# A change to a kernel

A Trainium2 kernel in Tile. Each change is traced through the code before it is run; then its result is given, and at the end why.

## The inputs

From the reference program:

~~~python
D_MODEL = 2048
BATCH = 1
SEQ = 256
DEPTH = 1
GRID_W = 64
GM_GROUPS = 8
GM_HEAD = 128
GM_WIDTH = GM_GROUPS * GM_HEAD
CHUNK = 128
NA_HEADS = 16
NA_HEAD_DIM = 64
NA_WIDTH = NA_HEADS * NA_HEAD_DIM
NA_KR = 8
NA_KC = 16
N_BRANCH = 2
IN_COLS = 2 * GM_WIDTH + 3 * NA_WIDTH + N_BRANCH * D_MODEL
D_FF = 5504
CONV_W = 3
RMS_EPS = 1e-6
LN_EPS = 1e-5
NEG_INF = -1e30
kernel_name = "hybrid_gmlp_natten_convffn_encoder"
_drawn_inputs = setup_inputs
def setup_inputs(seed: int = 0) -> dict:
    key = jax.random.key(seed)
    ks = jax.random.split(key, 17)
    f32 = jnp.float32
    n = lambda k, s: jax.random.normal(k, s, f32)
    return {
        "x": n(ks[0], (BATCH, SEQ, D_MODEL)),
        "norm_mix": 1.0 + 0.1 * n(ks[1], (DEPTH, D_MODEL)),
        "w_in": n(ks[2], (DEPTH, D_MODEL, IN_COLS)) * D_MODEL ** -0.5,
        "gm_ln_g": 1.0 + 0.1 * n(ks[3], (DEPTH, GM_WIDTH)),
        "gm_ln_b": 0.01 * n(ks[4], (DEPTH, GM_WIDTH)),
        "gm_w_s": n(ks[5], (DEPTH, GM_GROUPS, CHUNK, CHUNK)) * CHUNK ** -0.5,
        "gm_b_s": 1.0 + 0.1 * n(ks[6], (DEPTH, GM_GROUPS, CHUNK)),
        "na_rpb": 0.5 * n(ks[7], (DEPTH, NA_HEADS, 2 * NA_KR - 1, 2 * NA_KC - 1)),
        "w_branch": n(ks[8], (DEPTH, GM_WIDTH + NA_WIDTH, D_MODEL)) * GM_WIDTH ** -0.5,
        "w_out": n(ks[9], (DEPTH, D_MODEL, D_MODEL)) * D_MODEL ** -0.5,
        "norm_ffn": 1.0 + 0.1 * n(ks[10], (DEPTH, D_MODEL)),
        "w_up": n(ks[11], (DEPTH, D_MODEL, 2 * D_FF)) * D_MODEL ** -0.5,
        "conv_k": n(ks[12], (DEPTH, CONV_W, 2 * D_FF)) * CONV_W ** -0.5,
        "conv_b": 0.01 * n(ks[13], (DEPTH, 2 * D_FF)),
        "w_down": n(ks[14], (DEPTH, D_FF, D_MODEL)) * D_FF ** -0.5,
        "norm_final": 1.0 + 0.1 * n(ks[15], (D_MODEL,)),
    }
def setup_inputs(seed=0):
    import zlib
    import numpy as np
    out = dict(_drawn_inputs(seed))
    spreads = {}
    factors = {'gm_ln_b': 8.0, 'conv_b': 8.0}
    for name, (base, spread) in spreads.items():
        noise = np.random.default_rng([zlib.crc32(name.encode()), seed]).standard_normal(out[name].shape)
        drawn = base * np.exp(spread * noise) if base else spread * noise
        out[name] = __import__('jax').numpy.asarray(drawn.astype(out[name].dtype))
    for name, factor in factors.items():
        out[name] = (out[name] * factor).astype(out[name].dtype)
    return out
~~~

## The kernel

This version passes the check below. Parts that the changes do not touch are left out, as marked.

~~~python
from contextlib import ExitStack
import concourse.bass as bass
import concourse.tile as tile
from concourse import mybir
from concourse._compat import with_exitstack
from concourse.masks import make_identity
F32 = mybir.dt.float32
F32R = mybir.dt.float32r
AF = mybir.ActivationFunctionType
OP = mybir.AluOpType
AX = mybir.AxisListType
PSUM = bass.MemoryType.PSUM
T = 256
D = 2048
NT = T // 128
KD = D // 128
GMW = 1024
GMG = 8
HEADS = 16
NAW = 1024
DFF = 5504
NF = DFF // 128
IN_COLS = 2 * GMW + 3 * NAW + 2 * D
U0, V0, Q0, K0, VA0, GA0, GB0 = 0, 1024, 2048, 3072, 4096, 5120, 7168
RPB_R, RPB_C = 15, 31
NEG = -1e30
ROWS = T // 64
NBLK = 4
WIN = 32
WIN0 = (0, 8, 24, 32)
UNION = 40
HPG = 4
RUN = (ROWS - 1) * RPB_C + WIN
RMS_EPS = 1e-6
LN_EPS = 1e-5
LOAD_AHEAD = 5
SPLIT_AHEAD = 3
WAKE = (9, 8)
@with_exitstack
def trunk_kernel(ctx, tc, x, norm_mix, w_in, ln_g, ln_b, w_s, b_s, rpb, w_branch, w_out,
                 norm_ffn, w_up, conv_k, conv_b, w_down, norm_final, out):
    nc = tc.nc
    ctx.enter_context(tc.manual_schedule())
    def pool(name, side="left", bufs=1, space=None):
        kw = {} if space is None else {"space": space}
        st = ExitStack()
        p = st.enter_context(tc.tile_pool(name=name, bufs=bufs, side=side, reuse_waits="tile", **kw))
        return p, st
    def keep(name, side="left", bufs=1, space=None):
        p, st = pool(name, side, bufs, space)
        ctx.push(st)
        return p
    psum = keep("psum", bufs=8, space=PSUM)
    const = keep("const")
    wpool = keep("weights")
    tmp = keep("tmp")
    hpool = keep("hT")
    ypool, y_st = pool("yT", "right")
    junk = tmp.tile([128, 512], F32, name="junk")
    def bank():
        return psum.tile([128, 512], F32, name="bank")
    pieces = []
    def plan(src, row0, nk, blocks):
        first = len(pieces)
        for k in range(0, nk, 2):
            pieces.append((src, row0 + k * 128, min(2, nk - k), blocks))
        return first
    raw, split_t = {}, {}
    n_loaded = [0]
    n_split = [0]
    first = {}
    def load_to(n):
        while n_loaded[0] < min(n, len(pieces)):
            i = n_loaded[0]
            n_loaded[0] += 1
            if i in preload:
                for f in preload[i]:
                    f()
            src, r0, kn, (c0, cn, nb, cs) = pieces[i]
            w = wpool.tile([128, 2, 512], F32, name="wraw", bufs=LOAD_AHEAD)
            ld = src.shape[-1]
            if i == 0:
                for k in range(kn):
                    if k:
                        load_x(256, 256)
                    nc.sync.dma_start(w[:, k, :cn], src[r0 + k * 128:r0 + (k + 1) * 128, c0:c0 + cn])
            elif nb == 1:
                nc.sync.dma_start(
                    w[:, :kn, :cn],
                    bass.AP(tensor=src.tensor, offset=src.offset + r0 * ld + c0,
                            ap=[[ld, 128], [128 * ld, kn], [1, cn]]))
            else:
                for b in range(nb):
                    nc.sync.dma_start(
                        w[:, :kn, b * cn:(b + 1) * cn],
                        bass.AP(tensor=src.tensor, offset=src.offset + r0 * ld + c0 + b * cs,
                                ap=[[ld, 128], [128 * ld, kn], [1, cn]]))
            raw[i] = w
    def split_to(n):
        while n_split[0] < min(n, len(pieces)):
            i = n_split[0]
            n_split[0] += 1
            src, r0, kn, (c0, cn, nb, cs) = pieces[i]
            w = raw.pop(i)
            h = wpool.tile([128, 2, 512], F32R, name="whi", bufs=SPLIT_AHEAD + 1)
            l = wpool.tile([128, 2, 512], F32R, name="wlo", bufs=SPLIT_AHEAD + 1)
            m = cn * nb
            def part(k):
                nc.scalar.activation(h[:, k, :m], w[:, k, :m], AF.Copy)
                nc.vector.tensor_sub(l[:, k, :m], w[:, k, :m], h[:, k, :m].bitcast(F32))
            if i:
                part(slice(0, kn))
            else:
                part(slice(0, 1))
                first["rest"] = lambda: part(slice(1, 2))
            split_t[i] = (h, l)
    tasks = {}
    preload = {}
    def at(i, f):
        tasks.setdefault(i, []).append(f)
    cur = [0]
    midway = {}
    def run_tasks(i):
        while tasks.get(i):
            tasks[i].pop(0)()
    def begin(i):
        cur[0] = i
        load_to(i + LOAD_AHEAD)
        if i == 0:
            gm_turn()
            split_to(1)
        if i < 5:
            run_tasks(i)
            split_to(i + 2 if i < 4 else i + SPLIT_AHEAD + 1)
        else:
            split_to(i + SPLIT_AHEAD + 1)
            run_tasks(i)
    def natural(src, row0, nk, c0, cn, acts, done):
        n0 = plan(src, row0, nk, (c0, cn, 1, 0))
        return ("nat", n0, nk, cn, acts, done)
    def stationary(src, row0, nk, c0, cn, nb, cs, acts, done):
        n0 = plan(src, row0, nk, (c0, cn, nb, cs))
        return ("ws", n0, nk, cn * nb, acts, done)
    def spread_products(g, ps, i, h, l):
        kind, n0, nk, m, acts, done = g
        k0 = 2 * (i - n0)
        def high(k):
            for b, p in enumerate(ps):
                nc.tensor.matmul(p, h[:, k - k0, b * 128:(b + 1) * 128], acts(k), start=k == 0, stop=k == nk - 1)
        def low(k):
            for b, p in enumerate(ps):
                nc.tensor.matmul(p[:, :T], l[:, k - k0, b * 128:(b + 1) * 128], acts(k)[:, 0, :],
                                 start=False, stop=False)
        for k in range(k0, min(k0 + 2, nk)):
            for f in (high, low) if k < nk - 1 else (low, high):
                f(k)
    def products(g, ps, i, b, h, l):
        kind, n0, nk, m, acts, done = g
        k0 = 2 * (i - n0)
        for kk in range(min(2, nk - k0)):
            k = k0 + kk
            a = acts(k)
            st, sp = k == 0, k == nk - 1
            p = ps[b][:, :m]
            xh = a[:, 0, b * 128:(b + 1) * 128]
            xl = a[:, 1, b * 128:(b + 1) * 128]
            nc.tensor.matmul(p, xh, h[:, kk, :m], start=st, stop=False)
            nc.tensor.matmul(p, xl, h[:, kk, :m], start=False, stop=False)
            nc.tensor.matmul(p, xh, l[:, kk, :m], start=False, stop=sp)
    def run_group(g, by_block=0):
        kind, n0, nk, m, acts, done = g
        nblk = NT if kind == "nat" else m // 128
        n1 = n0 + (nk + 1) // 2
        ps = None
        for i in range(n0, n1 - by_block):
            begin(i)
            h, l = split_t.pop(i)
            if ps is None:
                ps = [bank() for _ in range(nblk)]
            if kind == "ws":
                spread_products(g, ps, i, h, l)
                continue
            for b in range(nblk):
                if b == 1 and i in midway:
                    midway.pop(i)()
                products(g, ps, i, b, h, l)
        if not by_block:
            done(ps, n1)
            return
        for b in range(nblk):
            for i in range(n1 - by_block, n1):
                if b == 0:
                    begin(i)
                products(g, ps, i, b, *split_t[i])
            done(ps, b)
    def finish_tasks():
        i = cur[0] + 1
        while any(tasks.values()):
            run_tasks(i)
            i += 1
    ident = const.tile([128, 128], F32)
    make_identity(nc, ident)
    xin, xin_st = pool("xin")
    xs = xin.tile([128, NT, D], F32)
    def load_x(c0, n):
        nc.sync.dma_start(xs[:, :, c0:c0 + n],
                          bass.AP(tensor=x.tensor, offset=x.offset + c0, ap=[[D, 128], [128 * D, NT], [1, n]]))
    def rows(src, off, n):
        return bass.AP(tensor=src.tensor, offset=src.offset + off, ap=[[128, n], [1, 128]])
    def vec_T(name, src, off, n, dst, queue=None):
        t = xin.tile([n, 128], F32, name=name)
        def load():
            (queue or nc.sync).dma_start(t, rows(src, off, n))
        def go():
            p = bank()
            nc.tensor.transpose(p[:, :n], t, ident[:n, :n])
            nc.vector.tensor_copy(dst, p[:, :n])
        return load, go
    gmix = const.tile([128, KD], F32)
    gffn = const.tile([128, KD], F32)
    ck = const.tile([128, 4, 2 * NF], F32)
    gm_load, gm_turn = vec_T("gm_rows", norm_mix, 0, KD, gmix, nc.scalar)
    gm_load()
    ws_raw = xin.tile([128, GMG, 128], F32)
    def load_ws():
        nc.sync.dma_start(ws_raw, bass.AP(tensor=w_s.tensor, offset=w_s.offset,
                                          ap=[[128, 128], [128 * 128, GMG], [1, 128]]))
    one = const.tile([128, 1], F32)
    nc.vector.memset(one, 1.0)
    def sqrt_ready():
        nc.scalar.activation(one, one, AF.Sqrt)
    sqrt_ready()
    wake = bank()
    def keep_awake(n):
        for _ in range(n):
            nc.tensor.transpose(wake[:, :128], ident, ident)
    keep_awake(WAKE[0])
    late = [vec_T("gf_rows", norm_ffn, 0, KD, gffn)]
    for j in range(3):
        late.append(vec_T(f"ck_rows{j}", conv_k, j * 2 * DFF, 2 * NF, ck[:, j, :]))
    late.append(vec_T("cb_rows", conv_b, 0, 2 * NF, ck[:, 3, :]))
    def rstd(name, ssum, n, eps):
        w = ssum.shape[-1]
        a = const.tile([128, w], F32, name=name + "_a")
        r = const.tile([128, w], F32, name=name + "_r")
        s = const.tile([128, w], F32, name=name + "_s")
        nc.vector.tensor_scalar(a, ssum, 1.0 / n, float(eps), op0=OP.mult, op1=OP.add)
        nc.scalar.activation(s, a, AF.Sqrt)
        nc.vector.reciprocal(r, s)
        nc.vector.tensor_mul(s, r, r)
        nc.vector.tensor_mul(s, s, a)
        nc.vector.tensor_scalar(s, s, -0.5, 1.5, op0=OP.mult, op1=OP.add)
        nc.vector.tensor_mul(r, r, s)
        return r
    def bcast_cols(name, r):
        rb = const.tile([128, T], F32, name=name)
        p = bank()
        for t in range(NT):
            nc.tensor.matmul(p[:, t * 128:(t + 1) * 128], r[:, t:t + 1].to_broadcast([128, 128]), ident,
                             start=True, stop=True)
        nc.scalar.activation(rb, p[:, :T], AF.Copy)
        return rb
    def split_pair(p, dsts, gs):
        for kk in range(2):
            nc.scalar.activation(dsts[kk][:, 0, :], p[:, kk * T:(kk + 1) * T], AF.Copy,
                                 scale=1.0 if gs is None else gs[:, kk:kk + 1])
        for kk in range(2):
            hi, lo, v = dsts[kk][:, 0, :].bitcast(F32), dsts[kk][:, 1, :], p[:, kk * T:(kk + 1) * T]
            if gs is None:
                nc.vector.tensor_sub(lo, v, hi)
            else:
                nc.vector.scalar_tensor_tensor(lo, v, gs[:, kk:kk + 1], hi, op0=OP.mult, op1=OP.subtract)
    def split_plain(p, dst):
        nc.scalar.activation(dst[:, 0, :], p, AF.Copy)
        nc.vector.tensor_sub(dst[:, 1, :], p, dst[:, 0, :].bitcast(F32))
    xT = [hpool.tile([128, 2, T], F32R, name=f"h{k}") for k in range(KD)]
    def x_chunk(c):
        p = bank()
        for kk in range(2):
            k = c * 2 + kk
            for t in range(NT):
                nc.tensor.transpose(p[:, kk * T + t * 128:kk * T + (t + 1) * 128],
                                    xs[:, t, k * 128:(k + 1) * 128], ident)
        split_pair(p, xT[2 * c:2 * c + 2], gmix[:, 2 * c:2 * c + 2])
    yT = [ypool.tile([128, 2, T], F32R, name=f"y{k}") for k in range(KD)]
    groups = []
    st1 = {}
    gm_pool = {}
    def ev_vg(j):
        def done(ps, i):
            if j == 0:
                at(i + 2, lambda: gelu_v(ps, i))
            else:
                gelu_v(ps, i)
        def gelu_v(ps, i):
            G = gm_pool["p"]
            if j == 0:
                gm_pool["v"] = [G.tile([128, GMW], F32, name=f"vg{t}") for t in range(NT)]
                gm_pool["sum"] = const.tile([128, NT, 2], F32, name="vsum")
            for t in range(NT):
                nc.scalar.activation(gm_pool["v"][t][:, j * 512:(j + 1) * 512], ps[t], AF.Gelu_apprx_tanh,
                                     scale=st1["r"][:, t:t + 1], accum_out=gm_pool["sum"][:, t, j:j + 1])
            if j == 1:
                at(i + 1, ln_stats)
        return done
    def ln_stats():
        i = cur[0]
        mu = const.tile([128, NT], F32, name="mu")
        nm = const.tile([128, NT], F32, name="nmu")
        s2 = const.tile([128, NT], F32, name="vs2")
        s4 = const.tile([128, NT, 2], F32, name="vs4")
        nr = const.tile([128, NT], F32, name="nmr")
# ... lines 313 to 316 left out
        def squares(t):
            for c in range(2):
                nc.scalar.activation(junk, gm_pool["v"][t][:, c * 512:(c + 1) * 512], AF.Square,
                                     bias=nm[:, t:t + 1], accum_out=s4[:, t, c:c + 1])
        def scale():
            nc.vector.tensor_add(s2, s4[:, :, 0], s4[:, :, 1])
            box["r"] = rstd("ln", s2, GMW, LN_EPS)
            nc.vector.tensor_mul(nr, nm, box["r"])
        def normal(t):
            v = gm_pool["v"][t]
            nc.scalar.activation(v, v, AF.Identity, scale=box["r"][:, t:t + 1], bias=nr[:, t:t + 1])
        def affine(t):
            v = gm_pool["v"][t]
            nc.vector.tensor_mul(v, v, gm_pool["g"])
            nc.vector.tensor_add(v, v, gm_pool["b"])
# ... lines 332 to 337 left out
    def ev_u(j):
        def done(ps, i):
            G = gm_pool["p"]
            if j == 0:
                gm_pool["u"] = [G.tile([128, T], F32, name=f"u{b}") for b in range(8)]
            us = combine(ps)
            for b in range(4):
                nc.vector.tensor_mul(us[b], us[b], st1["rb"])
            def act():
                for b in range(4):
                    nc.scalar.activation(gm_pool["u"][j * 4 + b], us[b], AF.Gelu_apprx_tanh)
            at(i + 1, act)
            for b in range(4):
                at(i + 3 + b, lambda g=j * 4 + b: mix(g))
        return done
    def combine(ps):
        outs = []
        bs = []
        for p in ps:
            t = tmp.tile([128, T], F32, name="tb", bufs=3)
            nc.scalar.activation(t, p[:, T:], AF.Copy)
            a = tmp.tile([128, T], F32, name="ta", bufs=6)
# ... lines 360 to 362 left out
    def mix(g):
# ... lines 364 to 367 left out
        y = gm_pool["p"].tile([128, T], F32, name="ya", bufs=1)
# ... lines 369 to 373 left out
    def ev_va(j):
        def done(ps, i):
            A = at_pool["p"]
            va = A.tile([128, NT, 512], F32, name="va", bufs=1)
            for t in range(NT):
                nc.scalar.activation(va[:, t, :], ps[t], AF.Copy, scale=st1["r"][:, t:t + 1])
            def windows(r):
                for b in range(NBLK):
                    c0 = (r % 2) * 64 + WIN0[b]
                    nc.gpsimd.dma_start(at_pool["v"][r * WIN:(r + 1) * WIN, b, j * 512:(j + 1) * 512],
                                        va[c0:c0 + WIN, r // 2, :])
            for r in range(ROWS):
                at(i + 1 + r // 2, lambda r=r: windows(r))
        return done
    def in_blocks(t):
        return t.rearrange("p (r b c) -> p b c r", r=ROWS, b=NBLK)[:, :, ::-1, ::-1]
    def packed(t):
        return t.rearrange("p (b c r) -> p b c r", b=NBLK, r=ROWS)
    def ev_qk(j):
        def done(ps, i):
            a = combine(ps)
            rows_of = (slice(0, 64), slice(64, 128))
            def spread(b):
                A = at_pool["p"]
                q, k, hp = a[b], a[2 + b], 2 * j + b
                KL = at_pool["kl"]
                nc.vector.tensor_mul(q, q, st1["rb"])
                nc.vector.tensor_mul(k, k, st1["rb"])
                Q, K = [], []
                for s in range(2):
                    own, oth = rows_of[s], rows_of[1 - s]
                    qs = A.tile([128, T], F32R, name=f"qs{s}")
                    ks = A.tile([128, T], F32R, name=f"ks{s}")
                    nc.scalar.activation(packed(qs[own]), in_blocks(q[own]), AF.Copy)
                    nc.scalar.activation(ks[own], k[own], AF.Copy)
                    nc.scalar.activation(ks[oth], k[own], AF.Copy)
                    nc.vector.tensor_sub(packed(qs[oth]), in_blocks(q[own]), packed(qs[own]).bitcast(F32))
                    nc.vector.tensor_sub(KL[s][own], k[own], ks[own].bitcast(F32))
                    Q.append(qs)
                    K.append(ks)
                at_pool["qk", hp] = (Q, K, KL)
            for b in range(2):
                at(i + 7 * b, lambda b=b: spread(b))
                attend(2 * j + b, i + 3 + 7 * b)
        return done
    def bias_start(i, g):
        A = at_pool["p"]
        runs = []
        def load(b, r):
            t, half = divmod(b, 2)
            if b % 2 == 0 and r == 0:
                runs.append(A.tile([128, HPG, 128], F32, name=f"run{t}"))
            nc.gpsimd.dma_start(
                runs[t][half * 64 + r:half * 64 + 64:ROWS, :, :RUN],
                bass.AP(tensor=rpb.tensor,
                        offset=rpb.offset + (g * HPG * RPB_R + ROWS + r) * RPB_C + WIN0[b] - 16 * b,
                        ap=[[1, 16], [RPB_R * RPB_C, HPG], [1, RUN]]))
        def keep_window(b):
# ... lines 432 to 437 left out
            if b == NBLK - 1:
                sides = sides[::-1]
            def select(dst, src, n, side):
                sign, base, k0, k1 = side
                nc.gpsimd.affine_select(out=dst[:, :, k0:k1], in_=src[:, :, k0:k1] if src is dst else src,
# ... lines 443 to 451 left out
        def mask(t):
            if t == 0:
                at_pool["bias", g] = A.tile([128, NT, HPG, 128], F32, name="bias")
            for b in (2 * t, 2 * t + 1):
                keep_window(b)
# ... lines 457 to 460 left out
    def attend(hp, i):
        A = at_pool["p"]
        box = {}
        def scores():
            Q, K, KL = at_pool.pop(("qk", hp))
# ... lines 466 to 473 left out
            sc = A.tile([128, 2, NT, 128], F32, name="sc", bufs=2)
# ... lines 475 to 483 left out
            mx = const.tile([128, 2, NT], F32, name="mx", bufs=2)
            sm = const.tile([128, 2, NT], F32, name="sm", bufs=2)
# ... lines 486 to 496 left out
        def weigh():
            sc, sm = box["p"], box["sm"]
            for s in range(2):
                for t in range(NT):
                    nc.vector.tensor_scalar(sc[:, s, t, :], sc[:, s, t, :], sm[:, s, t:t + 1], None, op0=OP.mult)
        def turn():
            sc = box["p"]
            pT = A.tile([128, 2, NT, 128], F32, name="pT", bufs=1)
# ... lines 505 to 529 left out
    mg = {}
    def ev_gate(br, j):
        def done(ps, i):
            g = mg["p"].tile([128, NT, 512], F32, name=f"g{br}", bufs=2)
            for t in range(NT):
                nc.scalar.activation(g[:, t, :], ps[t], AF.Sigmoid, scale=st1["r"][:, t:t + 1])
            mg[br, j] = g
        return done
    def ev_branch(br, j):
        def done(ps, i):
            g = mg[br, j]
            for t in range(NT):
                nc.vector.tensor_mul(g[:, t, :], ps[t], g[:, t, :])
            if br == 1:
                for t in range(NT):
                    nc.vector.tensor_add(g[:, t, :], g[:, t, :], mg[0, j][:, t, :])
                at(i + 2, lambda: turn_m(j))
        return done
    def turn_m(j):
        if j == 0:
            mg["mp"], mg["m_st"] = pool("mT", "left")
            mg["mT"] = [mg["mp"].tile([128, 2, T], F32R, name=f"m{k}") for k in range(KD)]
# ... lines 552 to 561 left out
    rs = {}
    def load_xr(j):
        xr = rs["p"].tile([128, NT, 512], F32, name="xr", bufs=2)
        nc.gpsimd.dma_start(xr, bass.AP(tensor=x.tensor, offset=x.offset + j * 512,
                                        ap=[[D, 128], [128 * D, NT], [1, 512]]))
        rs["xr", j] = xr
    def ev_out(j):
        def done(ps, i):
            x2, xr = rs["x2"], rs["xr", j]
            for t in range(NT):
                nc.vector.tensor_add(x2[:, t, j * 512:(j + 1) * 512], ps[t], xr[:, t, :])
            if j < 2:
                load_xr(j + 2)
            at(i + 2, lambda: turn_x2(j))
            for t in range(NT):
                nc.scalar.activation(junk, x2[:, t, j * 512:(j + 1) * 512], AF.Square,
                                     accum_out=rs["ss"][:, t, j:j + 1])
            if j == 3:
                at(i + 2, norm2)
        return done
    def norm2():
        s = const.tile([128, NT], F32, name="ss2")
        nc.vector.tensor_reduce(s, rs["ss"], axis=AX.X, op=OP.add)
        r = rstd("n2", s, D, RMS_EPS)
        at(cur[0] + 3, lambda: rs.__setitem__("rb", bcast_cols("rb2", r)))
    def turn_x2(j):
        x2 = rs["x2"]
        for k2 in range(2):
# ... lines 590 to 596 left out
            for kk in range(2):
                rs["h", k + kk] = hpool.tile([128, 2, T], F32R, name=f"h{k + kk}")
            split_pair(p, (rs["h", k], rs["h", k + 1]), gffn[:, k:k + 2])
    ff = {}
    def ev_up(f0, nb):
        def done(ps, i):
            n = nb
            a = []
            for p in ps:
                t = tmp.tile([128, T], F32, name="tb", bufs=3)
                nc.scalar.activation(t, p[:, T:], AF.Copy)
                u = tmp.tile([128, T], F32, name="ta", bufs=6)
                nc.vector.tensor_add(u, p[:, :T], t)
                a.append(u)
            def conv(b):
                c = []
                for u, ch in ((a[b], f0 + b), (a[n + b], NF + f0 + b)):
                    nc.vector.tensor_mul(u, u, rs["rb"])
                    v = ff["p"].tile([128, T], F32, name="tc", bufs=4)
                    nc.scalar.activation(v, u, AF.Identity, scale=ck[:, 1, ch:ch + 1], bias=ck[:, 3, ch:ch + 1])
                    c.append((u, v, ch))
                for u, v, ch in c:
                    nc.vector.scalar_tensor_tensor(v[:, 1:], u[:, :T - 1], ck[:, 0, ch:ch + 1], v[:, 1:],
                                                   op0=OP.mult, op1=OP.add)
                    nc.vector.scalar_tensor_tensor(v[:, :T - 1], u[:, 1:], ck[:, 2, ch:ch + 1], v[:, :T - 1],
                                                   op0=OP.mult, op1=OP.add)
                at(cur[0] + 1, lambda: gate(b, c[0][1], c[1][1]))
            def gate(b, g, v):
                nc.scalar.activation(g, g, AF.Silu)
                nc.vector.tensor_mul(g, g, v)
                at(cur[0] + 1, lambda: split_plain(g, ff["a"][f0 + b]))
            at(i + 1, lambda: conv(0))
            if n > 1:
                at(i + (5 if f0 + 3 == NF else 3), lambda: conv(1))
        return done
    fin = {}
    def add_down(ps, t, j):
        x2 = rs["x2"]
        c = slice(j * 512, (j + 1) * 512)
        nc.vector.tensor_add(x2[:, t, c], ps[t], x2[:, t, c])
        nc.scalar.activation(junk, x2[:, t, c], AF.Square, accum_out=fin["ss"][:, t, j:j + 1])
    def ev_down(j):
        def done(ps, i):
            for t in range(NT):
                add_down(ps, t, j)
            x2 = rs["x2"]
            for t in range(NT):
                c = slice(j * 512, (j + 1) * 512)
                nc.vector.tensor_mul(x2[:, t, c], x2[:, t, c], fin["g", j])
            if j < 2:
                fin["load"]()
        return done
    def finish_start():
        fin["part"] = const.tile([128, NT], F32, name="part")
        nc.vector.tensor_reduce(fin["part"], fin["ss"][:, :, 0:3], axis=AX.X, op=OP.add)
        nc.vector.tensor_scalar(fin["part"], fin["part"], 1.0 / D, RMS_EPS, op0=OP.mult, op1=OP.add)
    def finish(ps, t):
# ... lines 654 to 656 left out
        y = hpool.tile([128, 512], F32, name=f"h{t}")
        nc.vector.tensor_mul(y, x2[:, t, last], fin["g", 3])
        a, r, q, e = (const.tile([128, 1], F32, name=f"{n}3{t}") for n in "arqe")
        nc.vector.tensor_scalar(a, fin["ss"][:, t, 3:4], 1.0 / D, fin["part"][:, t:t + 1], op0=OP.mult, op1=OP.add)
        nc.scalar.activation(q, a, AF.Sqrt)
        nc.vector.reciprocal(r, q)
        nc.vector.scalar_tensor_tensor(e, r, r, a, op0=OP.mult, op1=OP.mult)
        nc.vector.tensor_scalar(e, e, -0.5, 1.5, op0=OP.mult, op1=OP.add)
        both = const.tile([128, 1], F32, name=f"b3{t}")
        for n, (c0, c1) in enumerate(((0, 256), (256, 768), (768, 1280), (1280, 1536), (1536, 2048))):
            v = x2[:, t, c0:c1]
            u = y if c1 == D else v
            if n == 2:
                nc.scalar.activation(v, u, AF.Copy, scale=both)
            else:
                nc.vector.tensor_scalar(v, u, r, e, op0=OP.mult, op1=OP.mult)
            if n == 0:
                nc.vector.tensor_mul(both, r, e)
        for n, (c0, c1) in enumerate(((0, 256), (256, 768), (1280, 1536), (768, 1280), (1536, 2048))):
            (nc.scalar if n == 3 else nc.sync).dma_start(out[0, t * 128:(t + 1) * 128, c0:c1], x2[:, t, c0:c1])
    w_in2 = w_in[0]
    w_br, w_o, w_u, w_d = w_branch[0], w_out[0], w_up[0], w_down[0]
    xt = lambda k: xT[k]
    g_vg = [natural(w_in2, 0, KD, V0 + j * 512, 512, xt, ev_vg(j)) for j in range(2)]
    g_u = [stationary(w_in2, 0, KD, U0 + j * 512, 512, 1, 0, xt, ev_u(j)) for j in range(2)]
    def g_va(j):
        return natural(w_in2, 0, KD, VA0 + j * 512, 512, xt, ev_va(j))
    def g_qk(j):
        return stationary(w_in2, 0, KD, Q0 + j * 256, 256, 2, K0 - Q0, xt, ev_qk(j))
    def g_gate(br, j):
        return natural(w_in2, 0, KD, (GA0, GB0)[br] + j * 512, 512, xt, ev_gate(br, j))
    def g_branch(br, j):
        return natural(w_br, br * 1024, 8, j * 512, 512, lambda k: yT[br * 8 + k], ev_branch(br, j))
# ... lines 690 to 694 left out
    g_o = [natural(w_o, 0, KD, j * 512, 512, lambda k: mg["mT"][k], ev_out(j)) for j in range(4)]
    g_up = []
    for f in range(0, NF, 2):
        nb = min(2, NF - f)
        g_up.append(stationary(w_u, 0, KD, f * 128, nb * 128, 2, DFF, lambda k: rs["h", k], ev_up(f, nb)))
    g_dn = [natural(w_d, 0, NF, j * 512, 512, lambda k: ff["a"][k], ev_down(j) if j < 3 else finish) for j in range(4)]
    preload[0] = [lambda: load_x(0, 256)]
    for c in range(2, 8):
        preload[c] = [lambda c=c: load_x(256 * c, 256)]
    at(0, lambda: x_chunk(0))
    at(0, lambda: first["rest"]())
    at(0, lambda: keep_awake(WAKE[1]))
    midway[0] = lambda: x_chunk(1)
    for c in range(2, 8):
        at(c - 1, lambda c=c: x_chunk(c))
    xsq = const.tile([128, NT, 4], F32)
    def x_stats(c):
        for t in range(NT):
            nc.scalar.activation(junk, xs[:, t, c * 512:(c + 1) * 512], AF.Square, accum_out=xsq[:, t, c:c + 1])
    def x_norm():
        s = const.tile([128, NT], F32, name="ss1")
        nc.vector.tensor_reduce(s, xsq, axis=AX.X, op=OP.add)
        r = rstd("n1", s, D, RMS_EPS)
        st1["r"] = r
    for c in range(4):
        at(5 + c, lambda c=c: x_stats(c))
    at(9, x_norm)
    at(12, lambda: st1.__setitem__("rb", bcast_cols("rb1", st1["r"])))
    G, G_st = pool("gmlp", "right")
    gm_pool["p"] = G
    gm_pool["wsT"] = G.tile([128, GMG, 128], F32, name="wsT")
    gm_pool["g"] = G.tile([128, GMW], F32, name="lng")
    gm_pool["b"] = G.tile([128, GMW], F32, name="lnb")
    gm_pool["bs"] = G.tile([128, GMG, 128], F32, name="bsb")
    preload[9] = [load_ws]
    for n, (dst, src) in enumerate(((gm_pool["g"], ln_g), (gm_pool["b"], ln_b),
                                    (gm_pool["bs"].rearrange("p a b -> p (a b)"), b_s))):
        preload[10 + n] = [lambda dst=dst, src=src: nc.sync.dma_start(
            dst, bass.AP(tensor=src.tensor, offset=src.offset, ap=[[0, 128], [1, GMW]]))]
    def turn_ws(h):
        p = bank()
        for g in range(4):
            nc.tensor.transpose(p[:, g * 128:(g + 1) * 128], ws_raw[:, h * 4 + g, :], ident)
        nc.vector.tensor_copy(gm_pool["wsT"][:, h * 4:h * 4 + 4, :].rearrange("p a b -> p (a b)"), p)
    at(14, lambda: turn_ws(0))
    at(15, lambda: turn_ws(1))
    preload[13] = [ld for ld, _ in late]
    for n, (_, f) in enumerate(late):
        at(17 + n // 2, f)
    for g in g_vg:
        run_group(g)
    run_group(g_u[0])
    xin_st.close()
    A, A_st = pool("attn")
    at_pool["p"] = A
    at_pool["kl"] = [A.tile([128, T], F32R, name=f"kl{s}") for s in range(2)]
    for s in range(2):
        nc.gpsimd.memset(at_pool["kl"][s][(1 - s) * 64:(2 - s) * 64].bitcast(F32), 0.0)
    at_pool["v"] = A.tile([128, NBLK, NAW], F32, name="vw")
    bias_start(g_u[1][1] + 2, 0)
    run_group(g_u[1])
    run_group(g_at[0])
    G_st.close()
    mg["p"], mg_st = pool("merge", "right")
    for g in g_at[1:]:
        run_group(g)
# ... lines 761 to 765 left out
    rs["ss"] = const.tile([128, NT, 4], F32, name="ss_2")
    def open_x2():
# ... lines 768 to 771 left out
        rs["x2"] = xp.tile([128, NT, D], F32, name="x2")
# ... lines 773 to 782 left out
    ff["a"] = [fa.tile([128, 2, T], F32R, name=f"a{k}") for k in range(NF)]
    fc = {}
    def open_conv():
        ff["p"], fc["st"] = pool("conv", "right")
# ... lines 787 to 789 left out
    def open_fin():
        fc["st"].close()
        fin["p"], fin_st = pool("fin", "right")
        ctx.push(fin_st)
        for _ in range(2):
            load_fin()
    fin["ss"] = const.tile([128, NT, 4], F32, name="ss_3")
    at(g_dn[0][1] + 6, open_fin)
    def load_fin():
        j = fin["next"] = fin.get("next", -1) + 1
        fin["g", j] = fin["p"].tile([128, 512], F32, name="gfin", bufs=2)
        nc.gpsimd.dma_start(fin["g", j], bass.AP(tensor=norm_final.tensor, offset=norm_final.offset + j * 512,
                                                 ap=[[0, 128], [1, 512]]))
    fin["load"] = load_fin
    at(g_dn[3][1], sqrt_ready)
    at(g_dn[3][1] + 2, finish_start)
    for g in g_dn[:3]:
        run_group(g)
    run_group(g_dn[3], SPLIT_AHEAD + 1)
    finish_tasks()
_INS = ['x', 'norm_mix', 'w_in', 'gm_ln_g', 'gm_ln_b', 'gm_w_s', 'gm_b_s', 'na_rpb', 'w_branch', 'w_out',
        'norm_ffn', 'w_up', 'conv_k', 'conv_b', 'w_down', 'norm_final']
_OUTS = [((1, 256, 2048), 'float32')]
def kernel(**inputs):
    import numpy as _np
    import concourse.bacc as _bacc
    import concourse.tile as _tile
    from concourse import mybir as _mybir
    from concourse.bass_utils import run_bass_kernel_spmd as _run
    nc = _bacc.Bacc("TRN2", target_bir_lowering=False, num_devices=1)
    arrays, args = {}, []
    for name in _INS:
        a = _np.ascontiguousarray(inputs[name])
        arrays[f"in_{name}_dram"] = a
        args.append(nc.dram_tensor(f"in_{name}_dram", a.shape, _mybir.dt.from_np(a.dtype), kind="ExternalInput").ap())
    for i, (shape, dtype) in enumerate(_OUTS):
        dt = _mybir.dt.from_np(_np.dtype(dtype))
        args.append(nc.dram_tensor(f"out_{i}_dram", shape, dt, kind="ExternalOutput").ap())
    with _tile.TileContext(nc) as tc:
        trunk_kernel(tc, *args)
    r = _run(nc, [arrays], core_ids=[0])
    got = tuple(r.results[0][f"out_{i}_dram"] for i in range(len(_OUTS)))
    return got[0]
~~~

## The check

Each version is built for the chip and then run in the instruction-level simulator with its race detector on. The run must end, and the outputs must be finite and agree with the reference within bounds. A version can fail by a data race, a semaphore race, a deadlock, NaN or inf, wrong values, a read of memory that it has not written, or a refusal by the build. The simulator fills memory that was never written with NaN and refuses most reads of bytes that still belong to an earlier tile. Tile gives a tile its slot at its first write; tiles of one tag take their slots in the order in which the code first writes them, while other ready work may be reordered; a deadlock over slots is found when the kernel is built. The race detector takes semaphore waits and drains, with what follows from them, as order. Queue order serves between TensorE's matmuls and transposes, except in the row-tile case below; on another engine it does not order a compute instruction's write after an earlier compute instruction's read, whatever the distance. It also counts as data races, when nothing orders them, two engines on one PSUM bank and 32-partition quadrant, reads included; two matmuls from different row tiles of one tiling mode into one bank and quadrant; and two Pool instructions in which different Q7 cores both read or both write the same 16 partitions, the cores being counted from each operand's start partition. A wait on an engine's compute instruction covers its earlier compute instructions. Most reads of SBUF or PSUM bytes last written under another tensor's name are refused, padding included.

## Change 1, to the kernel above

~~~diff
--- before.py
+++ after.py
@@ -33,12 +33,74 @@
 RUN = (ROWS - 1) * RPB_C + WIN
 RMS_EPS = 1e-6
 LN_EPS = 1e-5
+BLOCK = 1024
 LOAD_AHEAD = 5
 SPLIT_AHEAD = 3
 WAKE = (9, 8)
+def weight_groups():
+    g = []
+    def add(key, w, row0, nk, *blocks):
+        g.append((key, w, row0, nk, blocks))
+    def gate(br, j):
+        add(("gate", br, j), "w_in", 0, KD, ((GA0, GB0)[br] + j * 512, 512))
+    def branch(br, j):
+        add(("branch", br, j), "w_branch", br * 1024, 8, (j * 512, 512))
+    def qk(j):
+        add(("qk", j), "w_in", 0, KD, (Q0 + j * 256, 256), (K0 + j * 256, 256))
+    for j in range(2):
+        add(("vg", j), "w_in", 0, KD, (V0 + j * 512, 512))
+    for j in range(2):
+        add(("u", j), "w_in", 0, KD, (U0 + j * 512, 512))
+    for j in range(2):
+        add(("va", j), "w_in", 0, KD, (VA0 + j * 512, 512))
+        qk(j)
+    gate(0, 0)
+    qk(2)
+    gate(1, 0)
+    qk(3)
+    gate(0, 1)
+    gate(1, 1)
+    for j in range(2):
+        branch(0, j)
+        branch(1, j)
+    for j in (2, 3):
+        gate(0, j)
+        gate(1, j)
+        branch(0, j)
+        branch(1, j)
+    for j in range(4):
+        add(("out", j), "w_out", 0, KD, (j * 512, 512))
+    for f in range(0, NF, 2):
+        nb = min(2, NF - f) * 128
+        add(("up", f), "w_up", 0, KD, (f * 128, nb), (DFF + f * 128, nb))
+    for j in range(4):
+        add(("down", j), "w_down", 0, NF, (j * 512, 512))
+    return g
+def weight_pieces():
+    out, starts, at = [], {}, 0
+    for key, w, row0, nk, blocks in weight_groups():
+        starts[key] = len(out)
+        cols = sum(n for _, n in blocks)
+        per = max(1, BLOCK // cols) if BLOCK % cols == 0 and cols > 256 else 2
+        for k in range(0, nk, per):
+            kn = min(per, nk - k)
+            out.append((w, row0 + k * 128, kn, blocks, at, kn * cols))
+            at += 128 * kn * cols
+    return out, starts, at
+def packed_weights(arrays):
+    import numpy as np
+    pieces, _, total = weight_pieces()
+    flat = np.empty(total, np.float32)
+    for w, r0, kn, blocks, at, n in pieces:
+        rows = arrays[w][0, r0:r0 + kn * 128].reshape(kn, 128, -1)
+        d = flat[at:at + 128 * n].reshape(128, kn, -1)
+        c = 0
+        for c0, cn in blocks:
+            d[:, :, c:c + cn] = rows[:, :, c0:c0 + cn].transpose(1, 0, 2)
+            c += cn
+    return flat
 @with_exitstack
-def trunk_kernel(ctx, tc, x, norm_mix, w_in, ln_g, ln_b, w_s, b_s, rpb, w_branch, w_out,
-                 norm_ffn, w_up, conv_k, conv_b, w_down, norm_final, out):
+def trunk_kernel(ctx, tc, x, x_turned, weights, vectors, ln_g, ln_b, w_s_turned, b_s, rpb, norm_final, out):
     nc = tc.nc
     ctx.enter_context(tc.manual_schedule())
     def pool(name, side="left", bufs=1, space=None):
@@ -59,12 +121,8 @@
     junk = tmp.tile([128, 512], F32, name="junk")
     def bank():
         return psum.tile([128, 512], F32, name="bank")
-    pieces = []
-    def plan(src, row0, nk, blocks):
-        first = len(pieces)
-        for k in range(0, nk, 2):
-            pieces.append((src, row0 + k * 128, min(2, nk - k), blocks))
-        return first
+    pieces, starts, _ = weight_pieces()
+    counts = {key: nk for key, _, _, nk, _ in weight_groups()}
     raw, split_t = {}, {}
     n_loaded = [0]
     n_split = [0]
@@ -76,35 +134,27 @@
             if i in preload:
                 for f in preload[i]:
                     f()
-            src, r0, kn, (c0, cn, nb, cs) = pieces[i]
+            _, _, kn, _, off, size = pieces[i]
             w = wpool.tile([128, 2, 512], F32, name="wraw", bufs=LOAD_AHEAD)
-            ld = src.shape[-1]
-            if i == 0:
-                for k in range(kn):
-                    if k:
-                        load_x(256, 256)
-                    nc.sync.dma_start(w[:, k, :cn], src[r0 + k * 128:r0 + (k + 1) * 128, c0:c0 + cn])
-            elif nb == 1:
-                nc.sync.dma_start(
-                    w[:, :kn, :cn],
-                    bass.AP(tensor=src.tensor, offset=src.offset + r0 * ld + c0,
-                            ap=[[ld, 128], [128 * ld, kn], [1, cn]]))
-            else:
-                for b in range(nb):
-                    nc.sync.dma_start(
-                        w[:, :kn, b * cn:(b + 1) * cn],
-                        bass.AP(tensor=src.tensor, offset=src.offset + r0 * ld + c0 + b * cs,
-                                ap=[[ld, 128], [128 * ld, kn], [1, cn]]))
+            cn = size // kn
+            parts = range(kn) if i == 0 else [slice(0, kn)]
+            for k in parts:
+                k0, k1 = (k, k + 1) if i == 0 else (0, kn)
+                if i == 0 and k:
+                    load_x(1)
+                src = bass.AP(tensor=weights.tensor, offset=weights.offset + off + k0 * cn,
+                              ap=[[size, 128], [cn, k1 - k0], [1, cn]])
+                nc.sync.dma_start(w[:, k0:k1, :cn], src)
             raw[i] = w
     def split_to(n):
         while n_split[0] < min(n, len(pieces)):
             i = n_split[0]
             n_split[0] += 1
-            src, r0, kn, (c0, cn, nb, cs) = pieces[i]
+            _, _, kn, _, _, size = pieces[i]
             w = raw.pop(i)
             h = wpool.tile([128, 2, 512], F32R, name="whi", bufs=SPLIT_AHEAD + 1)
             l = wpool.tile([128, 2, 512], F32R, name="wlo", bufs=SPLIT_AHEAD + 1)
-            m = cn * nb
+            m = size // kn
             def part(k):
                 nc.scalar.activation(h[:, k, :m], w[:, k, :m], AF.Copy)
                 nc.vector.tensor_sub(l[:, k, :m], w[:, k, :m], h[:, k, :m].bitcast(F32))
@@ -119,7 +169,6 @@
     def at(i, f):
         tasks.setdefault(i, []).append(f)
     cur = [0]
-    midway = {}
     def run_tasks(i):
         while tasks.get(i):
             tasks[i].pop(0)()
@@ -127,7 +176,6 @@
         cur[0] = i
         load_to(i + LOAD_AHEAD)
         if i == 0:
-            gm_turn()
             split_to(1)
         if i < 5:
             run_tasks(i)
@@ -135,12 +183,9 @@
         else:
             split_to(i + SPLIT_AHEAD + 1)
             run_tasks(i)
-    def natural(src, row0, nk, c0, cn, acts, done):
-        n0 = plan(src, row0, nk, (c0, cn, 1, 0))
-        return ("nat", n0, nk, cn, acts, done)
-    def stationary(src, row0, nk, c0, cn, nb, cs, acts, done):
-        n0 = plan(src, row0, nk, (c0, cn, nb, cs))
-        return ("ws", n0, nk, cn * nb, acts, done)
+    def group(kind, key, acts, done):
+        n = pieces[starts[key]]
+        return (kind, starts[key], counts[key], n[5] // n[2], acts, done)
     def spread_products(g, ps, i, h, l):
         kind, n0, nk, m, acts, done = g
         k0 = 2 * (i - n0)
@@ -151,8 +196,8 @@
             for b, p in enumerate(ps):
                 nc.tensor.matmul(p[:, :T], l[:, k - k0, b * 128:(b + 1) * 128], acts(k)[:, 0, :],
                                  start=False, stop=False)
-        for k in range(k0, min(k0 + 2, nk)):
-            for f in (high, low) if k < nk - 1 else (low, high):
+        for f in (high, low) if (i - n0) % 2 == 0 else (low, high):
+            for k in range(k0, min(k0 + 2, nk)):
                 f(k)
     def products(g, ps, i, b, h, l):
         kind, n0, nk, m, acts, done = g
@@ -181,8 +226,6 @@
                 spread_products(g, ps, i, h, l)
                 continue
             for b in range(nblk):
-                if b == 1 and i in midway:
-                    midway.pop(i)()
                 products(g, ps, i, b, h, l)
         if not by_block:
             done(ps, n1)
@@ -202,29 +245,15 @@
     make_identity(nc, ident)
     xin, xin_st = pool("xin")
     xs = xin.tile([128, NT, D], F32)
-    def load_x(c0, n):
-        nc.sync.dma_start(xs[:, :, c0:c0 + n],
-                          bass.AP(tensor=x.tensor, offset=x.offset + c0, ap=[[D, 128], [128 * D, NT], [1, n]]))
-    def rows(src, off, n):
-        return bass.AP(tensor=src.tensor, offset=src.offset + off, ap=[[128, n], [1, 128]])
-    def vec_T(name, src, off, n, dst, queue=None):
-        t = xin.tile([n, 128], F32, name=name)
-        def load():
-            (queue or nc.sync).dma_start(t, rows(src, off, n))
-        def go():
-            p = bank()
-            nc.tensor.transpose(p[:, :n], t, ident[:n, :n])
-            nc.vector.tensor_copy(dst, p[:, :n])
-        return load, go
-    gmix = const.tile([128, KD], F32)
-    gffn = const.tile([128, KD], F32)
-    ck = const.tile([128, 4, 2 * NF], F32)
-    gm_load, gm_turn = vec_T("gm_rows", norm_mix, 0, KD, gmix, nc.scalar)
-    gm_load()
-    ws_raw = xin.tile([128, GMG, 128], F32)
-    def load_ws():
-        nc.sync.dma_start(ws_raw, bass.AP(tensor=w_s.tensor, offset=w_s.offset,
-                                          ap=[[128, 128], [128 * 128, GMG], [1, 128]]))
+    xk = xin.tile([128, KD, T], F32)
+    def load_x(k0, n=1):
+        nc.sync.dma_start(xk[:, k0:k0 + n, :], x_turned[:, k0:k0 + n, :])
+    def load_rows(t):
+        nc.sync.dma_start(xs[:, t, :], x[0, t * 128:(t + 1) * 128, :])
+    vec = const.tile([128, 2 * KD + 8 * NF], F32)
+    gmix, gffn = vec[:, :KD], vec[:, KD:2 * KD]
+    ck = vec[:, 2 * KD:].rearrange("p (j f) -> p j f", j=4)
+    nc.scalar.dma_start(gmix, vectors[:, :KD])
     one = const.tile([128, 1], F32)
     nc.vector.memset(one, 1.0)
     def sqrt_ready():
@@ -235,10 +264,6 @@
         for _ in range(n):
             nc.tensor.transpose(wake[:, :128], ident, ident)
     keep_awake(WAKE[0])
-    late = [vec_T("gf_rows", norm_ffn, 0, KD, gffn)]
-    for j in range(3):
-        late.append(vec_T(f"ck_rows{j}", conv_k, j * 2 * DFF, 2 * NF, ck[:, j, :]))
-    late.append(vec_T("cb_rows", conv_b, 0, 2 * NF, ck[:, 3, :]))
     def rstd(name, ssum, n, eps):
         w = ssum.shape[-1]
         a = const.tile([128, w], F32, name=name + "_a")
@@ -260,11 +285,11 @@
                              start=True, stop=True)
         nc.scalar.activation(rb, p[:, :T], AF.Copy)
         return rb
-    def split_pair(p, dsts, gs):
-        for kk in range(2):
+    def split_pair(p, dsts, gs, part=(0, 1)):
+        for kk in part:
             nc.scalar.activation(dsts[kk][:, 0, :], p[:, kk * T:(kk + 1) * T], AF.Copy,
                                  scale=1.0 if gs is None else gs[:, kk:kk + 1])
-        for kk in range(2):
+        for kk in part:
             hi, lo, v = dsts[kk][:, 0, :].bitcast(F32), dsts[kk][:, 1, :], p[:, kk * T:(kk + 1) * T]
             if gs is None:
                 nc.vector.tensor_sub(lo, v, hi)
@@ -274,14 +299,9 @@
         nc.scalar.activation(dst[:, 0, :], p, AF.Copy)
         nc.vector.tensor_sub(dst[:, 1, :], p, dst[:, 0, :].bitcast(F32))
     xT = [hpool.tile([128, 2, T], F32R, name=f"h{k}") for k in range(KD)]
-    def x_chunk(c):
-        p = bank()
-        for kk in range(2):
-            k = c * 2 + kk
-            for t in range(NT):
-                nc.tensor.transpose(p[:, kk * T + t * 128:kk * T + (t + 1) * 128],
-                                    xs[:, t, k * 128:(k + 1) * 128], ident)
-        split_pair(p, xT[2 * c:2 * c + 2], gmix[:, 2 * c:2 * c + 2])
+    def x_chunk(c, part=(0, 1)):
+        split_pair(xk[:, 2 * c:2 * c + 2, :].rearrange("p k t -> p (k t)"), xT[2 * c:2 * c + 2],
+                   gmix[:, 2 * c:2 * c + 2], part)
     yT = [ypool.tile([128, 2, T], F32R, name=f"y{k}") for k in range(KD)]
     groups = []
     st1 = {}
@@ -289,7 +309,7 @@
     def ev_vg(j):
         def done(ps, i):
             if j == 0:
-                at(i + 2, lambda: gelu_v(ps, i))
+                at(i + 6, lambda: gelu_v(ps, i))
             else:
                 gelu_v(ps, i)
         def gelu_v(ps, i):
@@ -674,39 +694,37 @@
                 nc.vector.tensor_mul(both, r, e)
         for n, (c0, c1) in enumerate(((0, 256), (256, 768), (1280, 1536), (768, 1280), (1536, 2048))):
             (nc.scalar if n == 3 else nc.sync).dma_start(out[0, t * 128:(t + 1) * 128, c0:c1], x2[:, t, c0:c1])
-    w_in2 = w_in[0]
-    w_br, w_o, w_u, w_d = w_branch[0], w_out[0], w_up[0], w_down[0]
     xt = lambda k: xT[k]
-    g_vg = [natural(w_in2, 0, KD, V0 + j * 512, 512, xt, ev_vg(j)) for j in range(2)]
-    g_u = [stationary(w_in2, 0, KD, U0 + j * 512, 512, 1, 0, xt, ev_u(j)) for j in range(2)]
+    g_vg = [group("nat", ("vg", j), xt, ev_vg(j)) for j in range(2)]
+    g_u = [group("ws", ("u", j), xt, ev_u(j)) for j in range(2)]
     def g_va(j):
-        return natural(w_in2, 0, KD, VA0 + j * 512, 512, xt, ev_va(j))
+        return group("nat", ("va", j), xt, ev_va(j))
     def g_qk(j):
-        return stationary(w_in2, 0, KD, Q0 + j * 256, 256, 2, K0 - Q0, xt, ev_qk(j))
+        return group("ws", ("qk", j), xt, ev_qk(j))
     def g_gate(br, j):
-        return natural(w_in2, 0, KD, (GA0, GB0)[br] + j * 512, 512, xt, ev_gate(br, j))
+        return group("nat", ("gate", br, j), xt, ev_gate(br, j))
     def g_branch(br, j):
-        return natural(w_br, br * 1024, 8, j * 512, 512, lambda k: yT[br * 8 + k], ev_branch(br, j))
+        return group("nat", ("branch", br, j), lambda k: yT[br * 8 + k], ev_branch(br, j))
     g_at = [g_va(0), g_qk(0), g_va(1), g_qk(1), g_gate(0, 0), g_qk(2), g_gate(1, 0), g_qk(3), g_gate(0, 1),
             g_gate(1, 1), g_branch(0, 0)]
     g_m = [g_branch(1, 0), g_branch(0, 1), g_branch(1, 1)]
     for j in (2, 3):
         g_m += [g_gate(0, j), g_gate(1, j), g_branch(0, j), g_branch(1, j)]
-    g_o = [natural(w_o, 0, KD, j * 512, 512, lambda k: mg["mT"][k], ev_out(j)) for j in range(4)]
-    g_up = []
-    for f in range(0, NF, 2):
-        nb = min(2, NF - f)
-        g_up.append(stationary(w_u, 0, KD, f * 128, nb * 128, 2, DFF, lambda k: rs["h", k], ev_up(f, nb)))
-    g_dn = [natural(w_d, 0, NF, j * 512, 512, lambda k: ff["a"][k], ev_down(j) if j < 3 else finish) for j in range(4)]
-    preload[0] = [lambda: load_x(0, 256)]
-    for c in range(2, 8):
-        preload[c] = [lambda c=c: load_x(256 * c, 256)]
-    at(0, lambda: x_chunk(0))
+    g_o = [group("nat", ("out", j), lambda k: mg["mT"][k], ev_out(j)) for j in range(4)]
+    g_up = [group("ws", ("up", f), lambda k: rs["h", k], ev_up(f, min(2, NF - f))) for f in range(0, NF, 2)]
+    g_dn = [group("nat", ("down", j), lambda k: ff["a"][k], ev_down(j) if j < 3 else finish) for j in range(4)]
+    preload[0] = [lambda: load_x(0)]
+    for c in range(1, 8):
+        preload[c] = [lambda c=c: load_x(2 * c, 2)]
+    at(0, lambda: x_chunk(0, (0,)))
     at(0, lambda: first["rest"]())
+    at(0, lambda: x_chunk(0, (1,)))
     at(0, lambda: keep_awake(WAKE[1]))
-    midway[0] = lambda: x_chunk(1)
+    at(0, lambda: x_chunk(1))
     for c in range(2, 8):
         at(c - 1, lambda c=c: x_chunk(c))
+    for t in range(NT):
+        preload[10 + t] = [lambda t=t: load_rows(t)]
     xsq = const.tile([128, NT, 4], F32)
     def x_stats(c):
         for t in range(NT):
@@ -717,30 +735,21 @@
         r = rstd("n1", s, D, RMS_EPS)
         st1["r"] = r
     for c in range(4):
-        at(5 + c, lambda c=c: x_stats(c))
-    at(9, x_norm)
-    at(12, lambda: st1.__setitem__("rb", bcast_cols("rb1", st1["r"])))
+        at(9 + c, lambda c=c: x_stats(c))
+    at(13, x_norm)
+    at(15, lambda: st1.__setitem__("rb", bcast_cols("rb1", st1["r"])))
     G, G_st = pool("gmlp", "right")
     gm_pool["p"] = G
     gm_pool["wsT"] = G.tile([128, GMG, 128], F32, name="wsT")
     gm_pool["g"] = G.tile([128, GMW], F32, name="lng")
     gm_pool["b"] = G.tile([128, GMW], F32, name="lnb")
     gm_pool["bs"] = G.tile([128, GMG, 128], F32, name="bsb")
-    preload[9] = [load_ws]
+    preload[12] = [lambda: nc.sync.dma_start(gm_pool["wsT"], w_s_turned)]
+    preload[16] = [lambda: nc.sync.dma_start(vec[:, KD:], vectors[:, KD:])]
     for n, (dst, src) in enumerate(((gm_pool["g"], ln_g), (gm_pool["b"], ln_b),
                                     (gm_pool["bs"].rearrange("p a b -> p (a b)"), b_s))):
-        preload[10 + n] = [lambda dst=dst, src=src: nc.sync.dma_start(
+        preload[13 + n] = [lambda dst=dst, src=src: nc.sync.dma_start(
             dst, bass.AP(tensor=src.tensor, offset=src.offset, ap=[[0, 128], [1, GMW]]))]
-    def turn_ws(h):
-        p = bank()
-        for g in range(4):
-            nc.tensor.transpose(p[:, g * 128:(g + 1) * 128], ws_raw[:, h * 4 + g, :], ident)
-        nc.vector.tensor_copy(gm_pool["wsT"][:, h * 4:h * 4 + 4, :].rearrange("p a b -> p (a b)"), p)
-    at(14, lambda: turn_ws(0))
-    at(15, lambda: turn_ws(1))
-    preload[13] = [ld for ld, _ in late]
-    for n, (_, f) in enumerate(late):
-        at(17 + n // 2, f)
     for g in g_vg:
         run_group(g)
     run_group(g_u[0])
@@ -807,8 +816,6 @@
         run_group(g)
     run_group(g_dn[3], SPLIT_AHEAD + 1)
     finish_tasks()
-_INS = ['x', 'norm_mix', 'w_in', 'gm_ln_g', 'gm_ln_b', 'gm_w_s', 'gm_b_s', 'na_rpb', 'w_branch', 'w_out',
-        'norm_ffn', 'w_up', 'conv_k', 'conv_b', 'w_down', 'norm_final']
 _OUTS = [((1, 256, 2048), 'float32')]
 def kernel(**inputs):
     import numpy as _np
@@ -816,12 +823,27 @@
     import concourse.tile as _tile
     from concourse import mybir as _mybir
     from concourse.bass_utils import run_bass_kernel_spmd as _run
+    a = {name: _np.asarray(v) for name, v in inputs.items()}
+    vectors = _np.concatenate([a["norm_mix"][0].reshape(KD, 128), a["norm_ffn"][0].reshape(KD, 128),
+                               a["conv_k"][0].reshape(3 * 2 * NF, 128), a["conv_b"][0].reshape(2 * NF, 128)])
+    laid_out = {
+        "x": a["x"],
+        "x_turned": a["x"][0].T.reshape(KD, 128, T).transpose(1, 0, 2),
+        "weights": packed_weights(a),
+        "vectors": vectors.T,
+        "ln_g": a["gm_ln_g"],
+        "ln_b": a["gm_ln_b"],
+        "w_s_turned": a["gm_w_s"][0].transpose(2, 0, 1),
+        "b_s": a["gm_b_s"],
+        "rpb": a["na_rpb"],
+        "norm_final": a["norm_final"],
+    }
     nc = _bacc.Bacc("TRN2", target_bir_lowering=False, num_devices=1)
     arrays, args = {}, []
-    for name in _INS:
-        a = _np.ascontiguousarray(inputs[name])
-        arrays[f"in_{name}_dram"] = a
-        args.append(nc.dram_tensor(f"in_{name}_dram", a.shape, _mybir.dt.from_np(a.dtype), kind="ExternalInput").ap())
+    for name, v in laid_out.items():
+        v = _np.ascontiguousarray(v)
+        arrays[f"in_{name}_dram"] = v
+        args.append(nc.dram_tensor(f"in_{name}_dram", v.shape, _mybir.dt.from_np(v.dtype), kind="ExternalInput").ap())
     for i, (shape, dtype) in enumerate(_OUTS):
         dt = _mybir.dt.from_np(_np.dtype(dtype))
         args.append(nc.dram_tensor(f"out_{i}_dram", shape, dt, kind="ExternalOutput").ap())
~~~

### Trace

1. The diff, in order.
- Host side: `weight_groups`, `weight_pieces` and `packed_weights` lay all weights in one flat DRAM array. The signature changes.
- `load_to` reads `weights`, and `split_to` takes `m = size // kn`.
- `midway` and `gm_turn` go. `group` replaces `natural`/`stationary`.
- `spread_products` reorders its high and low passes.
- Pool xin: `xk` [128,16,256] comes; `ws_raw` and the row tiles go. `vec` replaces `gmix`, `gffn`, `ck`.
- `split_pair` gets `part`. `x_chunk` reads SBUF instead of transposing into a bank.
- Gelu of vg0 moves from piece 10 to 14, x statistics to 9..12, `x_norm` to 13, `rb1` to 15.
- `wsT` and the vectors arrive by DMA. `kernel()` builds the layouts.

2. Piece numbering. `per` is 2 for cols=512 (1024//512). For the last up group cols = 128+128 = 256, which fails `cols > 256`, so again 2. A 16-tile group has 8 pieces; down has 43 tiles, hence 22 pieces, the last with kn=1, size 512. This agrees with `n1 = n0 + (nk + 1) // 2` and `k0 = 2 * (i - n0)`.

3. Does the list order equal the run order? List: vg0, vg1, u0, u1, va0, qk0, va1, qk1, gate00, qk2, gate10, qk3, gate01, gate11, branch00, branch10, branch01, branch11, then j=2,3 gates and branches, out, up, down. `g_at` ends in `g_branch(0, 0)` and `g_m` begins with `g_branch(1, 0), g_branch(0, 1), g_branch(1, 1)`. They match item for item.

4. Weight bytes. Host: `d` is [128, kn, cols], filled from `rows[...].transpose(1, 0, 2)`, so element (p,k,c) is at `at + p*kn*cols + k*cols + c`. Device: `[[size,128],[cn,k1-k0],[1,cn]]` with size=kn*cols. Piece 0: size 1024, k=0 offset 0, k=1 offset 512. A middle piece, qk: blocks Q0+j*256 and K0+j*256 fill columns 0..255 and 256..511, as the old two DMAs did. Up f=42: columns 5376..5503 and 10880..11007, cols 256, destination `w[:, 0:2, :256]`, and `m`=256. Last down piece: rows 5376..5503, one k. `flat[...].reshape` of a contiguous slice is a view, so the assignments reach `flat`. The five tensors come to about 61 million elements, each piece inside the total.

5. Does the new product order break accumulation? First piece: high(0) with `start=True` on each bank, high(1), low(0), low(1). High writes all 512 columns, so the bits are set before any low. By the Trainium skill's PSUM page, a matmul without the first flag adds where bits are set. Middle piece i-n0=3: low(6), low(7), high(6), high(7). Last, i-n0=7: low(14), low(15), high(14), then high(15) with `stop=True`. Every ws group has nk=16, so its last piece is odd and the stop is the final write. Each bank belongs to one group and gets one start. Sound.

6. x_turned: `x[0].T.reshape(16,128,256).transpose(1,0,2)` gives [p,k,t] = x[t, 128k+p], what the transposes produced. Loads: k=0 in `preload[0]`, k=1 through `load_x(1)` inside piece 0, then `load_x(2*c, 2)` for c=1..7, all 16 tiles. Is any tile read before its load is written in the program? begin(0) calls load_to(5), covering k=0..9; the tasks at 0 read k=0..3. x_chunk(2) at 1 reads k=4,5. x_chunk(7) at 6 reads 14,15, loaded at begin(3). Products at piece 7 take xT[14], xT[15], written in begin(6). The order at 0 is x_chunk part 0, `first["rest"]`, part 1, then x_chunk(1). `first["rest"]` is set by `split_to(1)` just before.

7. Operands in x_chunk: the ACTIVATE reads SBUF with a [128,1] scale; `scalar_tensor_tensor` reads xk and hi, both SBUF from partition 0, with a gmix pointer also at 0. One quadrant, so the hang condition of the skill's VectorE page is absent. The output is float32r as before, and `part` merely selects kk.

8. Vectors: 16+16+258+86 = 376 rows, transposed to [128,376]; `vec` is 2*16+8*43=376. Columns 0..15 are norm_mix, 16..31 norm_ffn, and 32 onward is j-major blocks of 86, where `ck[:, 3, :]` is conv_b. The first DMA writes `gmix` before x_chunk(0). The rest comes with `preload[16]` at begin(11), while gffn and ck are read only from turn_x2 and conv. The DMAs cover disjoint columns.

9. `preload` keys: 0..7, 10, 11, 12, 16, and 13..15. No key overwrites another. xs rows: keys 10, 11, issued by begin(6) and begin(7). `x_stats(0)` is at 9, so writes precede reads. xsq fills at 9..12, x_norm at 13, rb1 at 15. Is `st1["r"]` there for gelu? vg0 ends with i=8, so gelu is at 14, after 13. vg1 ends with i=16 and runs gelu at once; `gm_pool["v"]` exists since 14, and ln_stats is at 17. ev_u(0) uses `rb` at 24.

10. Banks: the wake bank, two for vg0, two for vg1, one for rb1 at 15: six of eight. u0 at 16 takes two free ones, then the wake bank and the first of vg0. The wake bank's last write is in task 0, and vg0's reader was issued at 14. The longer hold closes no cycle, since vg1's matmuls need nothing from gelu. PSUM readers use tiles whose waits Tile draws. The removed banks only lower pressure.

11. Could the sync queue block ACT for ever? x_stats waits on load_rows(1), behind pieces up to 10; piece 10 needs piece 5's wraw slot, split in begin(4). Issued earlier, so no cycle.

12. wsT: `gm_w_s[0].transpose(2,0,1)` is [j,g,i] = w_s[g,i,j], the result of the old turn. It is loaded with `preload[12]` at begin(8); mix starts at 27. lng, lnb and bsb arrive by begin(10), before ln_stats at 17. The bodies of mix and ln_stats are partly left out.

13. Space. xin: 16384+16384 = 32768 bytes, previously 16384+4096+6*512 = 23552. Rough total with xin open: weights 53248, tmp 11264, hT 32768, yT 32768, gmlp 33792 from printed tiles, xin 32768, const near 5 KiB: about 202 KB of about 212,800 bytes. Also, `attn` opens beside the same gmlp; its printed tiles exceed 32768 (vw 16384, kl 2048, va 4096, qs/ks 4096, run 4096, bias 4096, sc 4096, pT 2048). Nothing printed suggests overflow.

14. Removed names: `w_in2`, `natural`, `plan`, `vec_T`, `ws_raw` and `midway` have no printed user left. Host argument order equals the signature: x, x_turned, weights, vectors, ln_g, ln_b, w_s_turned, b_s, rpb, norm_final. apply, attend, bias_start, combine, finish, keep_window, open_x2, scores, soft, turn, turn_m and turn_x2 are partly left out and not guessed at.

15. Weighing: no fault was found. The riskiest new accesses are gelu_v of vg0 needing `st1["r"]`, closed by `at(13, x_norm)` before `at(i + 6, ...)` = 14, and the packed source, closed by the matching strides in step 4. The forecast is that the version passes; what risk remains lies in space and the unseen lines.

Verdict before the run: it passes the check (chance of passing: 90 in 100).

### Result

The version passed the check. It also gave the right result on a Trainium2 chip.

## Why change 1 passed

A near version deadlocked:

~~~text
DeadlockException: Deadlock detected!
Tile whi_1118 (needed by I-1120, InstActivation from kernel.py::159) is waiting for a slot of tag 'whi' (without tag= or offset=, a tile's tag is its name) of pool 'weights' (bufs=4); all of that tag's slots are held by whi_1102, whi_1106, whi_1110, whi_1114.
Tile wraw_169 (needed by I-170, InstDMACopy from kernel.py::147) is waiting for a slot of tag 'wraw' (without tag= or offset=, a tile's tag is its name) of pool 'weights' (bufs=5); all of that tag's slots are held by wraw_156, wraw_159, wraw_162, wraw_165, wraw_167.
If the tiles on a line above must be live at the same time, raise bufs= for their tag or give some of them another tag.
[cut]
~~~

From that version to this one:

~~~diff
--- before.py
+++ after.py
@@ -135,7 +135,7 @@
                 for f in preload[i]:
                     f()
-            _, _, kn, _, off, n = pieces[i]
+            _, _, kn, _, off, size = pieces[i]
             w = wpool.tile([128, 2, 512], F32, name="wraw", bufs=LOAD_AHEAD)
-            cn = n // kn
+            cn = size // kn
             parts = range(kn) if i == 0 else [slice(0, kn)]
             for k in parts:
@@ -144,5 +144,5 @@
                     load_x(1)
                 src = bass.AP(tensor=weights.tensor, offset=weights.offset + off + k0 * cn,
-                              ap=[[n, 128], [cn, k1 - k0], [1, cn]])
+                              ap=[[size, 128], [cn, k1 - k0], [1, cn]])
                 nc.sync.dma_start(w[:, k0:k1, :cn], src)
             raw[i] = w
@@ -151,9 +151,9 @@
             i = n_split[0]
             n_split[0] += 1
-            _, _, kn, _, _, n = pieces[i]
+            _, _, kn, _, _, size = pieces[i]
             w = raw.pop(i)
             h = wpool.tile([128, 2, 512], F32R, name="whi", bufs=SPLIT_AHEAD + 1)
             l = wpool.tile([128, 2, 512], F32R, name="wlo", bufs=SPLIT_AHEAD + 1)
-            m = n // kn
+            m = size // kn
             def part(k):
                 nc.scalar.activation(h[:, k, :m], w[:, k, :m], AF.Copy)
@@ -192,9 +192,9 @@
         def high(k):
             for b, p in enumerate(ps):
-                nc.tensor.matmul(p, h[:, k - k0, b * 128:(b + 1) * 128], acts(k), start=k == 0, stop=k == nk - 2)
+                nc.tensor.matmul(p, h[:, k - k0, b * 128:(b + 1) * 128], acts(k), start=k == 0, stop=k == nk - 1)
         def low(k):
             for b, p in enumerate(ps):
                 nc.tensor.matmul(p[:, :T], l[:, k - k0, b * 128:(b + 1) * 128], acts(k)[:, 0, :],
-                                 start=False, stop=k == nk - 1)
+                                 start=False, stop=False)
         for f in (high, low) if (i - n0) % 2 == 0 else (low, high):
             for k in range(k0, min(k0 + 2, nk)):
~~~

The easiest place to break is the loop bound of the two look-ahead functions. Both `load_to(n)` and `split_to(n)` test `while n_loaded[0] < min(n, len(pieces))` (or `n_split[0]`) on every trip. This change unpacks a new sixth field inside those loops, and here it is called `size`, so `load_to(5)` stops after five pieces, which is what `bufs=LOAD_AHEAD` holds.

The near version unpacked it as `n`, overwriting the bound. After piece 0, `n` is 1024. Every later size is 1024 or 512, above the 472 pieces, so each loop runs to the end of the list. The message fits: wraw_169 is one more load with five slots held, and whi_1118 a fifth split with four held.

Likely cycle: whi_1118's activation waits for piece 0's matmuls. They need `x_chunk`, whose activations come later in the ScalarE order. In the near version `first["rest"]` does not help piece 0 either: `part`, `w`, `h` and `l` are variables of the one `split_to` call, so after the overrun they name the last piece.

The rule comes from the code (Python rebinding) and the message (slots per tag). The `stop` edit names no slot. By the Trainium skill's PSUM page, `last_mm` has no observable effect on hardware. Its effect alone is not run.

The trace in hindsight. The pass rests mainly on steps 2 to 6 and 9, which match the code. Step 6 takes "load_to(5), covering k=0..9" as given and never checks that the bound survives the new unpacking, which is the risk the near version exposed.

Step 8 is false: "`preload[16]` at begin(11)". Piece 16 needs `load_to(17)`, so begin(12). Step 12 is false: "lng, lnb and bsb arrive by begin(10)". Keys 13 to 15 are issued in begin(9) to begin(11), still before 17. Neither changes the outcome.

Step 13's rough total and the left-out bodies in steps 12 and 14 were open doubts. The pass settles that the build found space and the check no fault there.

To carry over. When a change adds an unpacked field or local inside a `while` loop whose bound is a parameter, check that the new name does not rebind that bound, then compare the trip count with the tag's `bufs`.
